# A change to a kernel

A Trainium2 kernel in raw Bass. Each change is traced through the code before it is run; then its result is given, and at the end why.

## The inputs

From the reference program:

~~~python
D_MODEL = 2048
BATCH = 1
SEQ = 256
DEPTH = 1
DEC_BATCH = 8
DEC_SEQ = 8
PAST_LEN = 2048
PAGE_SIZE = 128
MIX_WIDTH = D_MODEL
POOL_WIDTH = MIX_WIDTH // 2
POOL_WINDOWS = (2, 4, 8, 16)
POOL_GROUPS = len(POOL_WINDOWS)
POOL_GROUP_DIM = POOL_WIDTH // POOL_GROUPS
POOL_CACHE = max(POOL_WINDOWS) - 1
HG_WIDTH = MIX_WIDTH - POOL_WIDTH
HG_HEAD_DIM = 128
HG_HEADS = HG_WIDTH // HG_HEAD_DIM
CHUNK = 16
D_FF = ((8 * D_MODEL // 3 + 255) // 256) * 256
IN_COLS = POOL_WIDTH + 4 * HG_WIDTH
EPS = 1e-6
kernel_name = "hybrid_pool_hgrn2_decode_step"
_drawn_inputs = setup_inputs
def setup_inputs(seed: int = 0) -> dict:
    key = jax.random.key(seed)
    ks = jax.random.split(key, 20)
    nrm = lambda k, s, sc: jax.random.normal(k, s, jnp.float32) * sc
    return {
        "x_prompt": nrm(ks[0], (BATCH, SEQ, D_MODEL), 1.0),
        "x_sample": nrm(ks[1], (DEC_BATCH, DEC_SEQ, D_MODEL), 1.0),
        "cache_pool": nrm(ks[2], (DEPTH, DEC_BATCH, POOL_CACHE, POOL_WIDTH), 1.0),
        "state_hgrn": nrm(ks[3], (DEPTH, DEC_BATCH, HG_HEADS, HG_HEAD_DIM, HG_HEAD_DIM), 0.3),
        "lb_param": nrm(ks[4], (DEPTH + 1, HG_WIDTH), 0.1),
        "norm1": 1.0 + nrm(ks[5], (DEPTH, D_MODEL), 0.02),
        "w_in": nrm(ks[6], (DEPTH, D_MODEL, IN_COLS), D_MODEL ** -0.5),
        "w_pool": nrm(ks[7], (DEPTH, POOL_GROUPS, POOL_GROUP_DIM, POOL_GROUP_DIM), POOL_GROUP_DIM ** -0.5),
        "pool_scale": 1.0 + nrm(ks[8], (DEPTH, POOL_WIDTH), 0.02),
        "hg_norm": 1.0 + nrm(ks[9], (DEPTH, HG_WIDTH), 0.02),
        "w_o": nrm(ks[10], (DEPTH, MIX_WIDTH, D_MODEL), MIX_WIDTH ** -0.5),
        "norm2": 1.0 + nrm(ks[11], (DEPTH, D_MODEL), 0.02),
        "w_gate": nrm(ks[12], (DEPTH, D_MODEL, D_FF), D_MODEL ** -0.5),
        "w_up": nrm(ks[13], (DEPTH, D_MODEL, D_FF), D_MODEL ** -0.5),
        "w_down": nrm(ks[14], (DEPTH, D_FF, D_MODEL), D_FF ** -0.5),
        "norm_f": 1.0 + nrm(ks[15], (D_MODEL,), 0.02),
    }
def setup_inputs(seed=0):
    import zlib
    import numpy as np
    out = dict(_drawn_inputs(seed))
    spreads = {}
    factors = {'pool_scale': 5.481, 'hg_norm': 7.692, 'norm2': 4.665, 'norm_f': 2.739}
    for name, (base, spread) in spreads.items():
        noise = np.random.default_rng([zlib.crc32(name.encode()), seed]).standard_normal(out[name].shape)
        drawn = base * np.exp(spread * noise) if base else spread * noise
        out[name] = __import__('jax').numpy.asarray(drawn.astype(out[name].dtype))
    for name, factor in factors.items():
        out[name] = (out[name] * factor).astype(out[name].dtype)
    return out
~~~

## The kernel

This version passes the check below. Parts that the changes do not touch are left out, as marked.

~~~python
from contextlib import ExitStack
import concourse.bass as bass
from concourse import mybir
F32 = mybir.dt.float32
F32R = mybir.dt.float32r
BF16 = mybir.dt.bfloat16
U32 = mybir.dt.uint32
ALU = mybir.AluOpType
ACT = mybir.ActivationFunctionType
MUL, ADD, SUB = ALU.mult, ALU.add, ALU.subtract
P = 128
D = 2048
KD = D // P
HD = D // 2
TP, NB, TS = 256, 8, 8
NS = NB * TS
HB, HS = NB // 2, NS // 2
N = TP + NS
CH = 128
NC = TP // CH
PW = 1024
WINDOWS = (2, 4, 8, 16)
NG = len(WINDOWS)
GC = PW // NG
CACHE = max(WINDOWS) - 1
HEADS = 8
FF = 5632
KF = FF // P
BLOCKS = 4
KB = KF // BLOCKS
# ... lines 31 to 34 left out
C_ID = 0
# ... lines 36 to 41 left out
U0 = 0
H0 = PW // P
# ... lines 44 to 46 left out
PER_BLOCK = 2 * KB + KD
# ... lines 48 to 67 left out
def hybrid_kernel(nc, cache_pool, state_hgrn, w_in, w_pool, w_o, w_gate, w_up, w_down,
# ... lines 69 to 75 left out
    with ctx:
        def keep(name, shape, dt=F32):
            return ctx.enter_context(nc.sbuf_tensor(name, shape, dt))
        def region(stack, tensors):
            return [stack.enter_context(nc.sbuf_tensor(n, s, d)) for n, s, d in tensors]
# ... lines 81 to 83 left out
        def sem(name):
            return ctx.enter_context(nc.semaphore(name))
        x1 = keep("x_res", [P, KD, N])
# ... lines 87 to 94 left out
        ones = keep("ones_mat", [P, P])
# ... lines 96 to 102 left out
        ystat = keep("y_stat", [P, 4, 3])
# ... lines 104 to 106 left out
        wp, cache_t, st_new = passing([
# ... lines 108 to 111 left out
        zg, sg, zu, hid, sq, acc = passing([(n, [P, N], F32) for n in ("zg", "sg", "zu", "hid", "sq", "acc")])
# ... lines 113 to 115 left out
        with ExitStack() as st:
            region(st, [("pad_ffn", [P, 10 * N], F32)])
            yp, ys = region(st, [("y_prompt", [P, KD, TP], F32), ("y_samples", [P, KD, NS], F32)])
# ... lines 119 to 124 left out
        km = region(early, [(f"km{l}", [P, CH], F32) for l in range(LP)])
        ks = [kx0[:, TP:N]] + [t[:, :] for t in region(early, [(f"ks{l}", [P, NS], F32) for l in range(1, LS + 1)])]
        UW = CACHE + TP + NB * (CACHE + TS)
# ... lines 128 to 133 stand in the diff
        vt, kt = region(late, [("vt", [P, 3, P], F32), ("kt", [P, 2, P], F32)])
        sc, scs = region(late, [("sc", [P, NC, CH], F32), ("scs", [P, P], F32)])
        s0, sn = region(late, [("s0", [P, NB, P], F32), ("sn", [P, NB, P], F32)])
        k3, v3 = region(late, [("k3", [P, 2, P], F32R), ("v3", [3 * HS, 2, P], F32R)])
        vm, = region(late, [("vm", [P, 2, HB, P], F32R)])
# ... lines 139 to 141 left out
        bank = [ctx.enter_context(nc.psum_tensor(f"bank{i}", [P, 512], F32)) for i in range(8)]
        zb, (SA, SB, SC, TV, TK, OT) = bank[:2], bank[2:]
        ident = cst[:, C_ID:C_ID + P]
# ... lines 145 to 152 left out
        raw_loaded = [sem("raw_loaded0"), sem("raw_loaded1")]
        hi_ready, lo_ready, piece_used, unit_read = (sem(n) for n in ("hi_ready", "lo_ready", "piece_used", "unit_read"))
        ident_loaded, masks_loaded, par_loaded, wp_loaded, cache_loaded, s0_loaded = (
            sem(n) for n in ("ident_loaded", "masks_loaded", "par_loaded", "wp_loaded",
                             "cache_loaded", "s0_loaded"))
        x_loaded = [sem(f"x_loaded{chunk}") for chunk in range(len(CHUNKS))]
        w_first = [sem(f"w_first{chunk}") for chunk in range(len(CHUNKS))]
        w2_loaded = [sem("w2_loaded0"), sem("w2_loaded1")]
        first_hi, first_lo, w3_loaded = (sem(n) for n in ("first_hi", "first_lo", "w3_loaded"))
        fill_done, lb_max, lb_exp, lb_ready = (
            sem(n) for n in ("fill_done", "lb_max", "lb_exp", "lb_ready"))
        dve_link, newton_step = sem("dve_link"), sem("newton_step")
# ... lines 165 to 173 stand in the diff
            sem(n) for n in ("zf_tanh", "f_ready", "prod_ready", "q_ready", "qr_ready", "qm_ready", "kx_ready",
                             "km_ready"))
        v_tr, k_tr, vt_ready, kt_ready, vm_ready, sc_mm, sc_put, put_go = (
            sem(n) for n in ("v_tr", "k_tr", "vt_ready", "kt_ready", "vm_ready", "sc_mm", "sc_put", "put_go"))
        v3_hi, v3_lo, k3_lo = (sem(n) for n in ("v3_hi", "v3_lo", "k3_lo"))
        st_mm, s1_ready, s2_ready, s2_stored, sdec_ready, sn_mm, sn_ready, sn_stored = (
            sem(n) for n in ("st_mm", "s1_ready", "s2_ready", "s2_stored", "sdec_ready", "sn_mm", "sn_ready", "sn_stored"))
        o_mm, o_squared, o_std, o_rec, o_scaled, o_back = (
            sem(n) for n in ("o_mm", "o_squared", "o_std", "o_rec", "o_scaled", "o_back"))
        g_act, gated, gm_hi, gm_lo, oss_fill, qm_zero = (
            sem(n) for n in ("g_act", "gated", "gm_hi", "gm_lo", "oss_fill", "qm_zero"))
# ... lines 185 to 193 stand in the diff
                eng.wait_ge(semaphore, value)
        HALF = ((0, 8), (8, 16))
        def first_raw(chunk):
            both = raw[:, :, :].rearrange("p s x -> p (s x)")[:, 2 * CHUNKS[chunk][0] * P:2 * CHUNKS[chunk][1] * P]
            return both.rearrange("p (k u c) -> p k u c", u=2, c=P)
# ... lines 199 to 205 stand in the diff
            m, m0 = n // 2 ** (level + 1), t0 // 2 ** (level + 1)
            return tl[level][:, m0:m0 + m, lo:lo + 2].unsqueeze(3).to_broadcast([P, m, 2, 2 ** level])
        def prod_in(level, which):
# ... lines 209 to 232 left out
            return ap.rearrange("p (m a j) -> p m a j", a=2, j=2 ** level)[:, :, 1, :]
        def kept(u):
            return xsq[:, 12 + u, :]
# ... lines 236 to 249 stand in the diff
                          w_first_two[:, k0:k1, :]).then_inc(w_first[chunk], 16)
        @block.sync
        def _(sp):
# ... lines 253 to 264 left out
            sp.dma_start(cst[:, C_ID:C_ID + P], consts[:, C_ID:C_ID + P]).then_inc(ident_loaded, 16)
            sp.wait_ge(first_lo, 4)
            for p, tiles in enumerate(HALF):
                pool_tile(2, 0, tiles).then_inc(w2_loaded[p], 16)
            sp.wait_ge(first_lo, len(CHUNKS))
            pool_tile(3, 1).then_inc(w3_loaded, 16)
            sp.dma_start(cache_t[:, :], cache_pool[0].rearrange("b t c -> (b t) c")).then_inc(cache_loaded, 16)
            sp.dma_start(cst[:, C_AI:C_END], consts[:, C_AI:C_END]).then_inc(masks_loaded, 16)
            for n in range(U0 + 4, H0):
                sp.wait_ge(lo_ready, 2 * n - 6)
                pool_tile(n, n % 2).then_inc(raw_loaded[n % 2], 16)
                if n == U0 + 4:
                    sp.dma_start(wp[:, :, :, :], w_pool[0].rearrange("g (k p) d -> p g k d", p=P)).then_inc(wp_loaded, 16)
            sp.dma_start(pool_sample[0, :, 0:CACHE - TS, :], cache_pool[0, :, TS:CACHE, :]).then_inc(out_done, 16)
# ... lines 279 to 284 left out
            with sp.Fori(0, BLOCKS) as b:
                with sp.Fori(0, KB) as j:
                    for k, view in enumerate((wg_v, wu_v)):
                        load(F0 + PER_BLOCK * b + 2 * j + k, k, view, (0, KD), (b * KB + j) * P)
# ... lines 289 to 298 stand in the diff
                     after_tile=None, own_bank=None, read=None, width=N):
                after(pe, unit_read, n - 1 if read is None else read)
                last_k = halves[1][1] - 1
                for p, (k0, k1) in enumerate(halves):
                    pe.wait_ge(hi_ready, 2 * n + p - 3)
                    pe.wait_ge(lo_ready, 2 * n + p - 3)
                    for k in range(k0, k1):
                        if tile_wait is not None:
                            tile_wait(k)
                        r_hi, r_lo = rhs(k)
                        cols = slice(k * P, (k + 1) * P)
                        out = (zb[par_] if own_bank is None else own_bank)[:, 0:width]
                        pe.matmul(out, whi[:, par_, cols], r_hi, start=(k == 0), stop=False)
                        pe.matmul(out, whi[:, par_, cols], r_lo, start=False, stop=False)
                        last = pe.matmul(out, wlo[:, par_, cols], r_hi, start=False, stop=(k == last_k))
                        if k == k1 - 1:
                            last.then_inc(piece_used, 1)
                        if after_tile is not None:
                            after_tile(k)
                    if between[p] is not None:
                        between[p]()
            def a_rhs(k):
# ... lines 321 to 333 left out
            for k in range(KD):
                pe.wait_ge(ahi_ready, k + 1)
                pe.wait_ge(alo_ready, k + 1)
                cols = slice(k * P, (k + 1) * P)
# ... lines 338 to 350 left out
            def rms_first():
                pe.wait_ge(fill_done, 3)
                pe.wait_ge(xsq_dve, 5)
                pe.matmul(TK[:, 0:N], ones[:, :], xsq[:, 0, :], start=True, stop=True).then_inc(rms_sum, 1)
            def cache_tiles(g):
# ... lines 356 to 358 left out
                for c in range(2):
                    cols = slice((2 * g + c) * P, (2 * g + c + 1) * P)
                    last = pe.transpose(OT[:, c * P:c * P + NB * CACHE], cache_t[:, cols],
                                        ident[0:NB * CACHE, 0:NB * CACHE])
                last.then_inc(cache_tr, 1)
            def pool_states(g):
                pe.wait_ge(tails_ready, g + 1)
                after(pe, st_copied, g)
                for c in range(2):
# ... lines 368 to 381 stand in the diff
                    cache_tiles(0)
                    rms_first()
            def fourth_end():
                cache_tiles(2)
# ... lines 386 to 396 stand in the diff
            unit(U0 + 3, 1, a_rhs, between=(None, lambda: cache_tiles(1)), after_tile=spread_rms, own_bank=TV, read=0)
            pe.wait_ge(first_kept, 1)
            unit(U0 + 4, 0, a_rhs, between=(None, fourth_end), read=0)
# ... lines 400 to 406 stand in the diff
                pe.transpose(TK[:, 0:P], kp[:, 0:CH], ident)
                pe.transpose(TK[:, P:TP], kp[:, CH:TP], ident)
                pe.transpose(TK[0:NS, TP:TP + P], ks[LS], ident).then_inc(k_tr, 1)
                pe.wait_ge(mp_lo_s, HEADS)
# ... lines 411 to 487 left out
                last.then_inc(sn_mm, 1)
            def rec_back(r):
                pe.wait_ge(o_scaled, r + 1)
# ... lines 491 to 497 stand in the diff
                unit(n, par_, a_rhs, between=(None, lambda: rec_scores(r, n)))
            def state_and_out(n, par_, r):
                unit(n, par_, a_rhs, between=(lambda: rec_state(r), lambda: rec_out(r)))
# ... lines 501 to 508 left out
            def part_of(j, k0, k1, used=0):
                for k in range(k0, k1):
                    if k % 8 == 0:
                        pe.wait_ge(hi_ready, 2 * (O0 + j) + k // 8 - 3)
                        pe.wait_ge(lo_ready, 2 * (O0 + j) + k // 8 - 3)
                    r_hi, r_lo = m_rhs(k)
                    cols = slice(k * P, (k + 1) * P)
                    out = zb[j][:, 0:N]
                    pe.matmul(out, whi[:, j, cols], r_hi, start=(k == 0), stop=False)
                    pe.matmul(out, whi[:, j, cols], r_lo, start=False, stop=False)
                    last = pe.matmul(out, wlo[:, j, cols], r_hi, start=False, stop=(k == KD - 1))
                if used:
                    last.then_inc(piece_used, used)
            own = KD - 1
            pe.wait_ge(unit_read, O0 - 1)
            pe.wait_ge(mp_lo_s, HEADS)
            pe.wait_ge(gm_hi, HEADS - 1)
            pe.wait_ge(gm_lo, HEADS - 1)
            part_of(0, 0, 8, used=1)
            rec_state(HEADS - 1)
# ... lines 529 to 541 stand in the diff
            def a2_tile(k):
                pe.wait_ge(h2_hi, k + 1)
                pe.wait_ge(h2_lo, k + 1)
            def rms_second():
                pe.wait_ge(x1_acc, KD)
                pe.matmul(TV[:, 0:N], ones[:, :], acc[:, :], start=True, stop=True).then_inc(stat_mm, 1)
            def ffn(b, first, final):
                n0 = F0 + PER_BLOCK * b
                if first:
                    unit(n0, 0, a_rhs, between=(rms_second, None), tile_wait=a2_tile)
# ... lines 552 to 555 left out
                nd = n0 + 2 * KB
# ... lines 557 to 559 left out
                unit(nd, 0, h_rhs, HALF_D, tile_wait=h_tile)
# ... lines 561 to 564 left out
                if final:
                    def prompt_rhs(k):
                        return h_hi[:, k, 0:TP], h_lo[:, k, 0:TP]
                    def sample_products(u, k0, k1):
# ... lines 569 to 571 left out
                        if k1 == KB:
                            last.then_inc(tail_mm, 1)
# ... lines 574 to 581 left out
                    pe.wait_ge(x2_acc, KD - 1)
                    prompt_squares(acc, True)
                    pe.wait_ge(last_sq, 1)
                    prompt_squares(sq, False).then_inc(stat_mm, 1)
# ... lines 586 to 592 stand in the diff
                    pe.matmul(TK[0:NS, 0:1], sq[:, TP:N], pick[:, 2:3], start=False, stop=False)
                    pe.wait_ge(last_sq, 3)
                    pe.matmul(TK[0:NS, 0:1], zu[:, 0:NS], pick[:, 2:3], start=False, stop=True).then_inc(stat_mm, 1)
                    pe.wait_ge(y_diag, 2)
                    pe.matmul(OT[:, 0:NS], ones[0:NS, :], zg[0:NS, TP:N], start=True, stop=True).then_inc(y_spread, 1)
# ... lines 598 to 602 left out
        def _(act):
            def split_hi(n, par_, halves=HALF):
                act.wait_ge(raw_loaded[par_], 8 * (n - par_) - 16)
                for p, tiles in enumerate(halves):
                    hi_piece(n, par_, p, tiles)
# ... lines 608 to 615 left out
            def square(k0):
# ... lines 617 to 650 left out
            for u in range(2):
                act.wait_ge(piece_used, 2 * u + 2)
                act.activation(kept(u), zb[u][:, 0:N], ACT.Copy).then_inc(first_kept, 1)
# ... lines 654 to 656 left out
            act.activation(xsq[:, 1, :], TK[:, 0:N], ACT.Sqrt, bias=epst[:, 0:1], scale=1.0 / D).then_inc(rms_std, 1)
            act.activation(xsq[:, 2, :], TK[:, 0:N], ACT.Identity, bias=epst[:, 0:1], scale=1.0 / D).then_inc(rms_mean, 1)
            def tail_copy(g):
                act.wait_ge(unit_read, U0 + 2 * g + 2)
                act.wait_ge(cache_in, g + 1)
                after(act, st_tr, g)
                for c in range(2):
                    row = uu[:, g % 2, c, :]
                    act.activation(tails[:, c, 0:NS].rearrange("p (b t) -> p b t", b=NB),
                                   row[:, CACHE + TP:UW].rearrange("p (b t) -> p b t", b=NB)[:, :, CACHE:CACHE + TS],
                                   ACT.Copy)
                    last = act.activation(tails[:, c, NS:], row[:, TP:TP + CACHE], ACT.Copy)
                last.then_inc(tails_ready, 1)
# ... lines 670 to 675 stand in the diff
                    act.wait_ge(pool_mm, j + 1)
                    act.activation(bp_hi[:, j, :], bk[:, 0:N], ACT.Copy, scale=pcol("pool_scale", j)).then_inc(mp_hi_s, 1)
# ... lines 678 to 681 left out
            act.activation(lbt[:, 1:3, :], lbt[:, 1:3, :], ACT.Exp).then_inc(lb_exp, 1)
            tail_copy(1)
# ... lines 684 to 700 stand in the diff
                after(act, kx_ready, (LP + 1) * h)
                after(act, qr_ready, (LP + 1) * h)
                act.wait_ge(zf_tanh, h + 1)
                act.activation(tl[0][:, :, 1:3], zf[:, :].rearrange("p (m a) -> p m a", a=2), ACT.Identity,
                               bias=lbt[:, 3, bass.ds(h, 1)], scale=lbt[:, 5, bass.ds(h, 1)]).then_inc(f_ready, 1)
# ... lines 706 to 718 left out
            def rec_tokens(r):
# ... lines 720 to 722 left out
                sample_rows(k3, TK, (0, 2)).then_inc(kt_ready, 1)
# ... lines 724 to 764 left out
            def gate_split(h):
                act.wait_ge(gated, h + 1)
                act.activation(bh_hi[:, h, :], ga[:, :], ACT.Copy).then_inc(gm_hi, 1)
# ... lines 768 to 783 left out
            state_copy(NG - 1)
            act.wait_ge(st_copied, NG)
            act.dma_start(pool_sample[0, :, CACHE - TS:CACHE, :], st_new[0:NS, :]).then_inc(out_done, 16)
# ... lines 787 to 798 stand in the diff
            with act.Fori(0, HEADS - 1) as i:
                turn(H0 + 4 * i + 4, i + 1, i)
                split_hi(H0 + 4 * i + 8, 0)
# ... lines 802 to 813 left out
            def h2_part(j):
                act.wait_ge(unit_read, O0 + j + 1)
                act.activation(a_hi[:, j, :], x1[:, j, :], ACT.Copy, scale=pcol("norm2", j)).then_inc(h2_hi, 1)
# ... lines 817 to 830 left out
            def ffn(b, first, final):
# ... lines 832 to 849 left out
                nd = n0 + 2 * KB
                def y_prompt(j):
                    act.wait_ge(unit_read, nd + j + 1)
                    act.activation(yp[:, j, :], x1[:, j, 0:TP], ACT.Copy, scale=pcol("norm_f", j)).then_inc(yg_ready, 1)
                def y_sample(j):
                    act.activation(ys[:, j, :], x1[:, j, TP:N], ACT.Copy, scale=pcol("norm_f", j)).then_inc(yg_ready, 1)
                def y_part(j):
                    y_prompt(j)
                    y_sample(j)
                if not final:
# ... lines 860 to 862 left out
                    split_hi(nd + KD - 1, 1, HALF_D)
                    split_hi(nd + KD, 0)
                else:
# ... lines 866 to 898 stand in the diff
            def link(ins):
                links[0] += 1
# ... lines 901 to 905 left out
            def lo_piece(n, par_, p, tiles):
                dve.wait_ge(hi_ready, 2 * n + p - 3)
                cols = slice(tiles[0] * P, tiles[1] * P)
# ... lines 909 to 921 left out
            def split_rest(out_lo, src, out_hi):
                return dve.tensor_tensor(out_lo, src, out_hi.bitcast(F32), SUB)
# ... lines 924 to 986 left out
            dve.wait_ge(pad_zero, 1)
            def u_part(ft):
# ... lines 989 to 998 left out
                dve.tensor_tensor(row[:, CACHE + TP:UW].rearrange("p (b t) -> p b t", b=NB)[:, :, CACHE:CACHE + TS],
                                  z[:, TP:N].rearrange("p (b t) -> p b t", b=NB),
                                  rbc[:, TP:N].rearrange("p (b t) -> p b t", b=NB), MUL).then_inc(unit_read, 1)
            def pool_means(g):
# ... lines 1003 to 1009 stand in the diff
                for c in range(2):
                    def seqs(ap):
                        return ap[:, c, CACHE + TP:UW].rearrange("p (b t) -> p b t", b=NB)[:, :, CACHE:CACHE + TS]
                    dve.scalar_tensor_tensor(out=pooled[:, c, TP:N].rearrange("p (b t) -> p b t", b=NB),
                                             in0=seqs(win), scalar=inv, in1=seqs(uu[:, g % 2]), op0=MUL, op1=SUB)
                dve.scalar_tensor_tensor(out=pooled[:, :, 16:TP], in0=win[:, :, CACHE + 16:CACHE + TP], scalar=inv,
                                         in1=uu[:, g % 2, :, CACHE + 16:CACHE + TP], op0=MUL, op1=SUB)
# ... lines 1017 to 1022 stand in the diff
                    dve.wait_ge(mp_hi_s, j + 1)
                    dve.scalar_tensor_tensor(out=bp_lo[:, j, :], in0=bk[:, 0:N], scalar=pcol("pool_scale", j),
                                             in1=bp_hi[:, j, :].bitcast(F32), op0=MUL, op1=SUB).then_inc(mp_lo_s, 1)
# ... lines 1026 to 1030 left out
            u_part(3)
            dve.wait_ge(masks_loaded, 16)
            lo_piece(U0 + 5, 1, 1, HALF[1])
# ... lines 1034 to 1050 stand in the diff
                after(dve, sdec_ready, h)
                after(dve, kx_ready, (LP + 1) * h)
                for l in range(LP):
# ... lines 1054 to 1058 left out
            def queries(h):
# ... lines 1060 to 1064 left out
                for l in range(LP):
                    n = N if l < LS - 1 else TP
                    dve.wait_ge(qr_ready, (LP + 1) * h + l + 1)
                    if l == LS - 1:
                        dve.tensor_tensor(qm[:, :].rearrange("p (b t) -> p b t", t=QSTEP)[:, :, 0:TS]
                                          .rearrange("p b (a j) -> p b a j", a=2),
                                          blocks_of(qr[l][:, TP:N], l, NS), times(l, NS, 0, TP), MUL).then_inc(qm_ready, 1)
# ... lines 1072 to 1116 left out
            def rec_sample_state(r):
                dve.wait_ge(sn_mm, r + 1)
                dve.wait_ge(sdec_ready, r + 1)
                for i, bk in enumerate((SA, SB)):
                    part = sn[:, 4 * i:4 * i + 4, :]
# ... lines 1122 to 1132 left out
            def rec_gate(r, src):
# ... lines 1134 to 1137 left out
                own = ga[:, TP:N].rearrange("p (g t) -> p g t", t=2 * TS)
                dve.scalar_tensor_tensor(out=own, in0=samples, scalar=pcol("hg_norm", r), in1=own,
                                         op0=MUL, op1=MUL).then_inc(gated, 1)
            def gate_lo(r):
                dve.wait_ge(gm_hi, r + 1)
                split_rest(bh_lo[:, r, :], ga[:, :], bh_hi[:, r, :]).then_inc(gm_lo, 1)
# ... lines 1144 to 1146 left out
            def turn(n, h, r):
# ... lines 1148 to 1160 left out
                queries(h)
                dve.wait_ge(o_back, r + 1)
                rec_gate(r, turned_bank())
# ... lines 1164 to 1172 stand in the diff
            split_lo(H0 + 3, 1)
# ... lines 1174 to 1189 stand in the diff
            scaled(O0 - 1, 1, zf[:, :]).then_inc(unit_read, 1)
            rec_scores(HEADS - 1)
            rec_sample_lo(HEADS - 1)
# ... lines 1193 to 1200 left out
            def mixed_sum(j, k):
                done(O0 + j)
                dve.tensor_tensor(x1[:, j, :], x1[:, j, :], zb[k][:, 0:N], ADD).then_inc(unit_read, 1)
            def mixed_lo(j):
                dve.wait_ge(h2_hi, j + 1)
                dve.scalar_tensor_tensor(out=a_lo[:, j, :], in0=x1[:, j, :], scalar=pcol("norm2", j),
                                         in1=a_hi[:, j, :].bitcast(F32), op0=MUL, op1=SUB).then_inc(h2_lo, 1)
# ... lines 1208 to 1217 left out
            def ffn(b, first, final):
# ... lines 1219 to 1246 left out
                nd = n0 + 2 * KB
# ... lines 1248 to 1272 left out
            dve.wait_ge(x2_acc, KD - 1)
            dve.tensor_tensor(sq[:, 0:TP], x1[:, KD - 1, 0:TP], x1[:, KD - 1, 0:TP], MUL).then_inc(last_sq, 1)
            def factors(rows, cols, nth):
                dve.wait_ge(rms_std, 2 + nth)
                y = ystat[rows, 2, cols]
                link(dve.reciprocal(y, ystat[rows, 0, cols]))
                dve.wait_ge(y_mean, nth)
# ... lines 1280 to 1311 stand in the diff
        @block.gpsimd
        def _(pool):
            for q in range(2):
                last = pool.memset(uu[:, q, :, 0:CACHE], 0.0)
            last.then_inc(pad_zero, 1)
            pool.wait_ge(newton_step, 3)
            for l in range(LP + 1):
                last = pool.memset(tl[l][:, :, :], 1.0)
            last.then_inc(t_ones, 1)
            steps = 0
            for g, w in enumerate(WINDOWS):
                pool.wait_ge(unit_read, U0 + 2 * g + 2)
                pool.wait_ge(cache_in, g + 1)
                after(pool, pooled_ready, g)
                src, dst, spare, first = uu[:, g % 2], wa, wb, 1
                span = 1
                while span < w:
# ... lines 1329 to 1331 left out
                    if span < w:
                        ins.then_inc(win_step, 1)
# ... lines 1334 to 1337 left out
                    src, dst, spare, first = dst, spare, dst, first + span
# ... lines 1339 to 1346 left out
            def keys(h):
# ... lines 1348 to 1356 left out
                for l in range(LP):
# ... lines 1358 to 1360 left out
                    pool.tensor_tensor(km[l][:, :].rearrange("p (m a j) -> p a m j", a=2, j=2 ** l),
                                       left_halves(src[:, :], l), one, MUL).then_inc(km_ready, 1)
# ... lines 1363 to 1373 left out
                    if l < LS:
                        last = pool.tensor_tensor(blocks_of(ks[l + 1], l, NS), blocks_of(ks[l], l, NS),
                                                  times(l, NS, 2, TP), MUL)
                    last.then_inc(kx_ready, 1)
# ... lines 1378 to 1383 stand in the diff
                rec_sample(h)
            pool.wait_ge(gm_lo, HEADS)
            pool.memset(acc[:, :], 0.0).then_inc(acc_zero, 1)
            pool.wait_ge(acc_zero, 1)
            with pool.Fori(0, KD) as j:
                pool.wait_ge(unit_read, O0 + j + 1)
                pool.tensor_tensor(sq[:, :], x1[:, j, :], x1[:, j, :], MUL).then_inc(x1_sq, 1)
                pool.wait_ge(x1_sq, j + 1)
                pool.tensor_tensor(acc[:, :], acc[:, :], sq[:, :], ADD).then_inc(x1_acc, 1)
                pool.wait_ge(x1_acc, j + 1)
            pool.wait_ge(stat_mm, 1)
            pool.memset(acc[:, :], 0.0).then_inc(acc_zero, 1)
            pool.wait_ge(acc_zero, 2)
            nd = F0 + PER_BLOCK * (BLOCKS - 1) + 2 * KB
            def x2_squares(j, width=N):
                pool.wait_ge(unit_read, nd + j + 1)
                tile = x1[:, j, 0:width] if width < N else x1[:, j, :]
                pool.tensor_tensor(sq[:, 0:width], tile, tile, MUL).then_inc(x2_sq, 1)
                pool.wait_ge(x2_sq, j + 1)
                pool.tensor_tensor(acc[:, 0:width], acc[:, 0:width], sq[:, 0:width], ADD).then_inc(x2_acc, 1)
                pool.wait_ge(x2_acc, j + 1)
            with pool.Fori(0, KD // 2 - 1) as i:
# ... lines 1406 to 1411 stand in the diff
    import numpy as np
    import concourse.bacc as bacc
# ... lines 1414 to 1432 left out
~~~

## The check

Each version is built for the chip and then run in the instruction-level simulator with its race detector on. The run must end, and the outputs must be finite and agree with the reference within bounds. A version can fail by a data race, a semaphore race, a deadlock, NaN or inf, wrong values, a read of memory that it has not written, or a refusal by the build. The simulator fills memory that was never written with NaN and refuses most reads of bytes that still belong to an earlier tile.

## Change 1, to the kernel above

~~~diff
--- before.py
+++ after.py
@@ -128,6 +128,11 @@
         uu, wa, wb, pooled, tails = passing([
             ("uu", [P, 2, 2, UW], F32), ("wa", [P, 2, UW], F32), ("wb", [P, 2, UW], F32), ("pooled", [P, 2, N], F32),
             ("tails", [P, 2, NS + CACHE], F32)])
+        with ExitStack() as st:
+            region(st, [(n, [P, 2, w], F32) for n, w in (("pad_uu", 2 * UW), ("pad_wa", UW), ("pad_wb", UW), ("pad_pooled", N),
+                                                         ("pad_tails", NS + CACHE))])
+            po_hi, po_lo, wp_hi, wp_lo = region(st, [(n, [P, 2, w], F32R) for n, w in (
+                ("po_hi", N), ("po_lo", N), ("wp_hi", GC), ("wp_lo", GC))])
         late = ExitStack()
         vv, = region(late, [("vv", [P, N], F32)])
         tm, qm = region(late, [("tm", [P, 3, P], F32), ("qm", [P, NB * QSTEP], F32)])
@@ -165,9 +170,9 @@
         xsq_act, xsq_dve, first_kept, rms_sum, rms_mean, rms_std, stat_mm = (
             sem(n) for n in ("xsq_act", "xsq_dve", "first_kept", "rms_sum", "rms_mean", "rms_std", "stat_mm"))
         ahi_ready, alo_ready = (sem(n) for n in ("ahi_ready", "alo_ready"))
-        t_ones, tails_ready, sc_zero, acc_zero, pad_zero, cache_tr, cache_in, win_step, win_ready, fix_ready, pooled_ready = (
-            sem(n) for n in ("t_ones", "tails_ready", "sc_zero", "acc_zero", "pad_zero", "cache_tr", "cache_in", "win_step", "win_ready", "fix_ready",
-                             "pooled_ready"))
+        t_ones, tails_ready, sc_zero, qm_clear, acc_zero, pad_zero, cache_tr, cache_in, win_step, win_ready, fix_ready, pooled_ready, po_hi_s, po_lo_s = (
+            sem(n) for n in ("t_ones", "tails_ready", "sc_zero", "qm_clear", "acc_zero", "pad_zero", "cache_tr", "cache_in", "win_step", "win_ready", "fix_ready",
+                             "pooled_ready", "po_hi_s", "po_lo_s"))
         pool_mm, mp_hi_s, mp_lo_s, st_tr, st_copied, out_done = (
             sem(n) for n in ("pool_mm", "mp_hi_s", "mp_lo_s", "st_tr", "st_copied", "out_done"))
         zf_tanh, f_ready, prod_ready, q_ready, qr_ready, qm_ready, kx_ready, km_ready = (
@@ -185,9 +190,9 @@
         x1_sq, x1_acc, h2_hi, h2_lo = (sem(n) for n in ("x1_sq", "x1_acc", "h2_hi", "h2_lo"))
         ffn_mean, gate_act, hid_ready, hid_hi, hid_lo = (
             sem(n) for n in ("ffn_mean", "gate_act", "hid_ready", "hid_hi", "hid_lo"))
-        yg_ready, x2_sq, x2_acc, last_sq, y_mean, y_scaled, y_diag, y_spread, tail_mm, tail_read = (
+        yg_ready, x2_sq, x2_acc, last_sq, y_mean, y_scaled, y_diag, y_spread, tail_mm, tail_read, spread_kept, pool_scaled = (
             sem(n) for n in ("yg_ready", "x2_sq", "x2_acc", "last_sq", "y_mean", "y_scaled", "y_diag", "y_spread", "tail_mm",
-                             "tail_read"))
+                             "tail_read", "spread_kept", "pool_scaled"))
         block = ctx.enter_context(nc.Block())
         def after(eng, semaphore, value):
             if not isinstance(value, int) or value > 0:
@@ -199,7 +204,8 @@
         def side_by_side(w, chunk):
             return w[:, :, CHUNKS[chunk][0] * P:CHUNKS[chunk][1] * P].rearrange("p u (k c) -> p k u c", c=P)
         HALF_D = ((0, 8), (8, KB))
-        Y_PIECES = ((0, 2), (2, 4), (4, 7), (7, 10), (10, 13), (13, 16))
+        DVE_PIECES = ((0, 2), (2, 4), (4, 6), (6, 8), (8, 10))
+        POOL_PIECES = ((10, 12), (12, 14), (14, 16))
         def blocks_of(ap, level, n):
             return ap[:, 0:n].rearrange("p (m a j) -> p m a j", a=2, j=2 ** level)
         def times(level, n, lo, t0=0):
@@ -236,14 +242,10 @@
         def load_x(eng, chunk):
             k0, k1 = CHUNKS[chunk]
             eng.dma_start(x1[:, k0:k1, :], x_turned[:, k0:k1, :]).then_inc(x_loaded[chunk], 16)
-        def store_turned(eng, first):
-            for i in range(first, len(Y_PIECES), 2):
-                a, b = Y_PIECES[i]
-                eng.wait_ge(y_scaled, i + 1)
-                eng.dma_start(yp_turned[:, a:b, :], yp[:, a:b, :]).then_inc(out_done, 16)
-            a, b = HALF[first]
-            eng.wait_ge(y_scaled, len(Y_PIECES) + first + 1)
-            eng.dma_start(ys_turned[:, a:b, :], ys[:, a:b, :]).then_inc(out_done, 16)
+        def store_prompt(eng, scaled_by, nth, piece):
+            a, b = piece
+            eng.wait_ge(scaled_by, nth)
+            eng.dma_start(yp_turned[:, a:b, :], yp[:, a:b, :]).then_inc(out_done, 16)
         def first_weights(eng, chunk):
             k0, k1 = CHUNKS[chunk]
             eng.dma_start(raw[:, :, :].rearrange("p s x -> p (s x)").rearrange("p (k c) -> p k c", c=2 * P)[:, k0:k1, :],
@@ -289,10 +291,16 @@
                 with sp.Fori(0, KD // 2) as j:
                     for k in range(2):
                         load(F0 + 2 * KB + PER_BLOCK * b + 2 * j + k, k, wd_v, (b * KB, KB), (2 * j + k) * P)
-            store_turned(sp, 0)
+            for i, piece in enumerate(DVE_PIECES):
+                store_prompt(sp, y_scaled, i + 1, piece)
+                if 0 < i < 1 + len(POOL_PIECES):
+                    store_prompt(sp, pool_scaled, i, POOL_PIECES[i - 1])
+            for i, (a, b) in enumerate(HALF):
+                sp.wait_ge(y_scaled, len(DVE_PIECES) + i + 1)
+                sp.dma_start(ys_turned[:, a:b, :], ys[:, a:b, :]).then_inc(out_done, 16)
             sp.wait_ge(s2_stored, 16 * HEADS)
             sp.wait_ge(sn_stored, 16 * HEADS)
-            sp.wait_ge(out_done, 16 * (3 + len(Y_PIECES) + len(HALF)))
+            sp.wait_ge(out_done, 16 * (3 + len(DVE_PIECES) + len(POOL_PIECES) + len(HALF)))
         @block.tensor
         def _(pe):
             def unit(n, par_, rhs, halves=HALF, between=(None, None), tile_wait=None,
@@ -368,14 +376,16 @@
                     last = pe.transpose(TK[0:NS + CACHE, c * P:(c + 1) * P], tails[:, c, :], ident)
                 last.then_inc(st_tr, 1)
             def pool_product(g):
-                pe.wait_ge(wp_loaded, 16)
-                pe.wait_ge(pooled_ready, g + 1)
+                pe.wait_ge(po_hi_s, 2 * g + 2)
+                pe.wait_ge(po_lo_s, 2 * g + 2)
                 for ct, bk in enumerate((SA, SB)):
                     if g >= 1:
                         pe.wait_ge(mp_lo_s, 2 * (g - 1) + ct + 1)
+                    cols = slice(ct * P, (ct + 1) * P)
                     for kc in range(2):
-                        last = pe.matmul(bk[:, 0:N], wp[:, g, kc, ct * P:(ct + 1) * P], pooled[:, kc, :],
-                                         start=(kc == 0), stop=(kc == 1))
+                        pe.matmul(bk[:, 0:N], wp_hi[:, kc, cols], po_hi[:, kc, :], start=(kc == 0), stop=False)
+                        pe.matmul(bk[:, 0:N], wp_hi[:, kc, cols], po_lo[:, kc, :], start=False, stop=False)
+                        last = pe.matmul(bk[:, 0:N], wp_lo[:, kc, cols], po_hi[:, kc, :], start=False, stop=(kc == 1))
                     last.then_inc(pool_mm, 1)
             def spread_rms(k):
                 if k == 9:
@@ -386,11 +396,10 @@
                 pool_states(0)
             def fifth_end():
                 pool_states(1)
-                pool_product(0)
             def sixth_mid():
                 cache_tiles(3)
+                pool_product(0)
             def sixth_end():
-                pool_product(1)
                 pool_states(2)
             pe.wait_ge(fill_done, 3)
             unit(U0 + 2, 0, a_rhs, own_bank=SC, read=0)
@@ -400,7 +409,7 @@
             pe.wait_ge(first_kept, 2)
             unit(U0 + 5, 1, a_rhs, between=(None, fifth_end), read=0)
             unit(U0 + 6, 0, a_rhs, between=(sixth_mid, sixth_end))
-            unit(U0 + 7, 1, a_rhs, between=(None, lambda: pool_product(2)))
+            unit(U0 + 7, 1, a_rhs, between=(lambda: pool_product(1), None))
             def rec_scores(r, n):
                 pe.wait_ge(kx_ready, (LP + 1) * (r + 1))
                 after(pe, k3_lo, r)
@@ -491,7 +500,10 @@
                 pe.transpose(OT[:, 0:P], tm[:, 0, :], ident)
                 pe.transpose(OT[:, P:TP], tm[:, 1, :], ident)
                 pe.transpose(OT[:, TP:TP + P], tm[:, 2, :], ident).then_inc(o_back, 1)
-            unit(H0, 0, a_rhs, between=(lambda: pool_states(NG - 1), None))
+            def first_head_mid():
+                pool_states(NG - 1)
+                pool_product(2)
+            unit(H0, 0, a_rhs, between=(first_head_mid, None))
             unit(H0 + 1, 1, a_rhs)
             unit(H0 + 2, 0, a_rhs, between=(lambda: pool_product(NG - 1), None))
             def scored_late(n, par_, r):
@@ -529,13 +541,13 @@
             part_of(0, 8, own)
             rec_out(HEADS - 1)
             pe.wait_ge(unit_read, O0)
-            part_of(1, 0, 10)
+            part_of(1, 0, 7)
             rec_back(HEADS - 1)
-            part_of(1, 10, own)
+            part_of(1, 7, 13)
             pe.wait_ge(gm_hi, HEADS)
             pe.wait_ge(gm_lo, HEADS)
             part_of(0, own, KD, used=1)
-            part_of(1, own, KD, used=2)
+            part_of(1, 13, KD, used=2)
             with pe.Fori(1, KD // 2) as i:
                 for k in range(2):
                     unit(O0 + 2 * i + k, k, m_rhs)
@@ -586,7 +598,8 @@
                     sample_products(0, 5, KB)
                     sample_products(1, 0, 3)
                     pe.wait_ge(y_diag, 1)
-                    pe.matmul(SC[:, 0:TP], ones[:, :], zg[:, 0:TP], start=True, stop=True).then_inc(y_spread, 1)
+                    for bk in (SC, zb[0]):
+                        pe.matmul(bk[:, 0:TP], ones[:, :], zg[:, 0:TP], start=True, stop=True).then_inc(y_spread, 1)
                     sample_products(1, 3, KB)
                     pe.matmul(TK[0:NS, 0:1], acc[:, TP:N], pick[:, 2:3], start=True, stop=False)
                     pe.wait_ge(last_sq, 2)
@@ -670,6 +683,12 @@
             def state_copy(g):
                 act.wait_ge(st_tr, g + 1)
                 act.activation(st_new[:, g * TP:(g + 1) * TP], TK[0:NS + CACHE, 0:TP], ACT.Copy).then_inc(st_copied, 1)
+            def pool_split(g):
+                act.wait_ge(wp_loaded, 16)
+                after(act, pool_mm, 2 * g)
+                act.activation(wp_hi[:, :, :], wp[:, g, :, :], ACT.Copy).then_inc(po_hi_s, 1)
+                act.wait_ge(pooled_ready, g + 1)
+                act.activation(po_hi[:, :, :], pooled[:, :, :], ACT.Copy).then_inc(po_hi_s, 1)
             def pool_hi(g):
                 for ct, bk in enumerate((SA, SB)):
                     j = 2 * g + ct
@@ -684,17 +703,19 @@
             cache_copy(2)
             state_copy(0)
             split_hi(U0 + 6, 0)
+            pool_split(0)
             act.wait_ge(raw_loaded[1], 8 * (U0 + 6) - 16)
             hi_piece(U0 + 7, 1, 0, HALF[0])
             state_copy(1)
-            pool_hi(0)
             hi_piece(U0 + 7, 1, 1, HALF[1])
             tail_copy(2)
             cache_copy(3)
+            pool_hi(0)
+            pool_split(1)
+            state_copy(2)
             split_hi(U0 + 8, 0)
             pool_hi(1)
-            state_copy(2)
-            pool_hi(2)
+            pool_split(2)
             def forget(h, n):
                 act.wait_ge(unit_read, n + 1)
                 act.activation(zf[:, :], zf[:, :], ACT.Tanh, scale=0.5).then_inc(zf_tanh, 1)
@@ -787,12 +808,14 @@
             act.dma_start(pool_prompt[0, 0], st_new[NS:NS + CACHE, :]).then_inc(out_done, 16)
             act.wait_ge(t_ones, 1)
             act.activation(warm[:, 0:1], epst[:, 0:1], ACT.Silu)
+            pool_hi(2)
             forget(0, H0)
             split_hi(H0 + 2, 0)
+            pool_split(NG - 1)
             silu_q(0, H0 + 1)
             split_hi(H0 + 3, 1)
             pool_hi(NG - 1)
-            act.wait_ge(sc_zero, 1)
+            act.wait_ge(sc_zero, 5)
             act.dma_start(s0[:, :, :], state_hgrn[0, :, 0, :, :].rearrange("b k v -> k b v")).then_inc(s0_loaded, 16)
             split_hi(H0 + 4, 0)
             act.wait_ge(out_done, 48)
@@ -866,33 +889,40 @@
                     act.wait_ge(s2_stored, 16 * HEADS)
                     act.wait_ge(sn_stored, 16 * HEADS)
                     split_hi(nd + 1, 1, HALF_D)
+                    split_hi(nd + 2, 0, HALF_D)
                     y_part(0)
                     act.activation(warm[:, 1:2], epst[:, 0:1], ACT.Sqrt)
-                    split_hi(nd + 2, 0, HALF_D)
-                    y_part(1)
                     with act.Fori(1, KD // 2 - 1) as j:
                         split_hi(nd + 2 * j + 1, 1, HALF_D)
+                        y_part(2 * j - 1)
+                        split_hi(nd + 2 * j + 2, 0, HALF_D)
                         y_part(2 * j)
-                        split_hi(nd + 2 * j + 2, 0, HALF_D)
-                        y_part(2 * j + 1)
                     split_hi(nd + KD - 1, 1, HALF_D)
+                    y_part(KD - 3)
                     y_prompt(KD - 2)
                     y_prompt(KD - 1)
                     act.wait_ge(stat_mm, 2)
                     act.activation(ystat[:, 0, 0:2], TV[:, 0:2], ACT.Sqrt, bias=epst[:, 0:1]).then_inc(rms_std, 1)
                     act.activation(ystat[:, 1, 0:2], TV[:, 0:2], ACT.Identity, bias=epst[:, 0:1]).then_inc(y_mean, 1)
-                    for u in range(2):
+                    def sample_square(u, square):
                         act.wait_ge(tail_read, u + 1)
-                        y_sample(KD - 2 + u)
+                        act.activation(square, x1[:, KD - 2 + u, TP:N], ACT.Square).then_inc(last_sq, 1)
+                    sample_square(0, sq[:, TP:N])
+                    act.wait_ge(y_spread, 2)
+                    act.activation(sg[:, 0:TP], zb[0][:, 0:TP], ACT.Copy).then_inc(spread_kept, 1)
+                    y_sample(KD - 2)
+                    sample_square(1, zu[:, 0:NS])
+                    y_sample(KD - 1)
                     act.wait_ge(stat_mm, 3)
                     act.activation(ystat[0:NS, 0, 2:3], TK[0:NS, 0:1], ACT.Sqrt, bias=epst[0:NS, 0:1]).then_inc(rms_std, 1)
                     act.activation(ystat[0:NS, 1, 2:3], TK[0:NS, 0:1], ACT.Identity, bias=epst[0:NS, 0:1])\
                        .then_inc(y_mean, 1)
+                    act.wait_ge(newton_step, 3 * (HEADS + 4))
+                    act.activation(zg[0:NS, TP:N], ident[0:NS, 0:NS], ACT.Copy, scale=ystat[0:NS, 2, 2:3]).then_inc(y_diag, 1)
             ffn(0, True, False)
             with act.Fori(1, BLOCKS - 1) as b:
                 ffn(b, False, False)
             ffn(BLOCKS - 1, False, True)
-            store_turned(act, 1)
         @block.vector
         def _(dve):
             links = [0]
@@ -1003,7 +1033,8 @@
                 win = (wa, wb, wa, wb)[g]
                 inv = 1.0 / WINDOWS[g]
                 dve.wait_ge(win_ready, g + 1)
-                after(dve, pool_mm, 2 * g)
+                after(dve, po_hi_s, 2 * g)
+                after(dve, po_lo_s, 2 * g)
                 dve.tensor_tensor(pooled[:, :, 0:16], win[:, :, CACHE:CACHE + 16],
                                   cst[:, C_IC + 16 * g:C_IC + 16 * g + 16].unsqueeze(1).to_broadcast([P, 2, 16]),
                                   MUL).then_inc(fix_ready, 1)
@@ -1017,6 +1048,11 @@
                 dve.wait_ge(fix_ready, g + 1)
                 dve.tensor_tensor(pooled[:, :, 0:16], pooled[:, :, 0:16], uu[:, g % 2, :, CACHE:CACHE + 16], SUB)\
                    .then_inc(pooled_ready, 1)
+            def pool_split(g):
+                dve.wait_ge(po_hi_s, 2 * g + 1)
+                dve.tensor_tensor(wp_lo[:, :, :], wp[:, g, :, :], wp_hi[:, :, :].bitcast(F32), SUB).then_inc(po_lo_s, 1)
+                dve.wait_ge(po_hi_s, 2 * g + 2)
+                split_rest(po_lo[:, :, :], pooled[:, :, :], po_hi[:, :, :]).then_inc(po_lo_s, 1)
             def pool_lo(g):
                 for ct, bk in enumerate((SA, SB)):
                     j = 2 * g + ct
@@ -1034,17 +1070,19 @@
             pool_means(0)
             u_part(4)
             split_lo(U0 + 6, 0)
+            pool_split(0)
             lo_piece(U0 + 7, 1, 0, HALF[0])
             pool_means(1)
-            pool_lo(0)
             u_part(5)
             lo_piece(U0 + 7, 1, 1, HALF[1])
             lower_bound()
+            pool_lo(0)
             u_part(6)
+            pool_split(1)
             split_lo(U0 + 8, 0)
+            pool_means(2)
             pool_lo(1)
-            pool_means(2)
-            pool_lo(2)
+            pool_split(2)
             u_part(7)
             def products(h):
                 dve.wait_ge(f_ready, h + 1)
@@ -1164,9 +1202,11 @@
                 gate_lo(r)
                 values(n + 2, 0)
             split_lo(H0 + 1, 1)
+            pool_lo(2)
             scaled(H0, 0, zf[:, :]).then_inc(unit_read, 1)
             split_lo(H0 + 2, 0)
             pool_means(NG - 1)
+            pool_split(NG - 1)
             dve.wait_ge(t_ones, 1)
             products(0)
             scaled(H0 + 1, 1, zq[:, :]).then_inc(unit_read, 1)
@@ -1174,16 +1214,12 @@
             pool_lo(NG - 1)
             dve.wait_ge(st_tr, NG)
             dve.wait_ge(pool_mm, 2 * NG)
-            dve.memset(sc[:, :, :], 0.0)
-            dve.memset(qm[:, :], 0.0)
-            dve.memset(vt[:, 2, :], 0.0)
-            dve.memset(k3[3 * HS:P, :, :].bitcast(F32), 0.0)
-            dve.memset(vm[3 * HS:P, :, :, :].bitcast(F32), 0.0)
-            dve.memset(scs[:, :], 0.0).then_inc(sc_zero, 1)
-            dve.wait_ge(sc_zero, 1)
+            dve.memset(qm[:, :], 0.0).then_inc(qm_clear, 1)
+            dve.wait_ge(qm_clear, 1)
             queries(0)
             values(H0 + 2, 0)
             split_lo(H0 + 4, 0)
+            dve.wait_ge(sc_zero, 5)
             with dve.Fori(0, HEADS - 1) as i:
                 turn(H0 + 4 * i + 4, i + 1, i)
                 split_lo(H0 + 4 * i + 8, 0)
@@ -1280,32 +1316,28 @@
                 newtons[0] = 3 * (HEADS + 1 + nth)
                 newton(y, ystat[rows, 1, cols], ystat[rows, 3, cols])
                 return y
-            def sample_tile(u, square):
+            def sample_tile(u):
                 dve.wait_ge(tail_mm, u + 1)
                 new = x1[:, KD - 2 + u, TP:N]
                 dve.tensor_tensor(new, new, (SA, SB)[u][:, 0:NS], ADD).then_inc(tail_read, 1)
-                dve.wait_ge(tail_read, u + 1)
-                dve.tensor_tensor(square, new, new, MUL).then_inc(last_sq, 1)
             def scale_prompt(i):
-                a, b = Y_PIECES[i]
+                a, b = DVE_PIECES[i]
                 dve.tensor_tensor(yp[:, a:b, :], yp[:, a:b, :], SC[:, 0:TP].unsqueeze(1).to_broadcast([P, b - a, TP]),
                                   MUL).then_inc(y_scaled, 1)
             y = factors(slice(0, P), slice(0, 2), 1)
             dve.tensor_tensor(zg[:, 0:TP].rearrange("p (c t) -> p c t", t=P), ident.unsqueeze(1).to_broadcast([P, 2, P]),
                               y.unsqueeze(2).to_broadcast([P, 2, P]), MUL).then_inc(y_diag, 1)
-            sample_tile(0, sq[:, TP:N])
+            sample_tile(0)
             dve.wait_ge(yg_ready, 2 * (KD - 2) + 2)
             dve.wait_ge(y_spread, 1)
-            for i in range(4):
+            for i in range(3):
                 scale_prompt(i)
-            sample_tile(1, zu[:, 0:NS])
+            sample_tile(1)
+            scale_prompt(3)
             scale_prompt(4)
-            y = factors(slice(0, NS), slice(2, 3), 2)
-            dve.tensor_tensor(zg[0:NS, TP:N], ident[0:NS, 0:NS], y.to_broadcast([NS, NS]), MUL).then_inc(y_diag, 1)
-            for i in range(5, len(Y_PIECES)):
-                scale_prompt(i)
+            factors(slice(0, NS), slice(2, 3), 2)
             dve.wait_ge(yg_ready, 2 * KD)
-            dve.wait_ge(y_spread, 2)
+            dve.wait_ge(y_spread, 3)
             for a, b in HALF:
                 dve.tensor_tensor(ys[:, a:b, :], ys[:, a:b, :], OT[:, 0:NS].unsqueeze(1).to_broadcast([P, b - a, NS]),
                                   MUL).then_inc(y_scaled, 1)
@@ -1378,6 +1410,12 @@
             pool.wait_ge(fill_done, 3)
             pool.wait_ge(masks_loaded, 16)
             keys(0)
+            pool.wait_ge(st_tr, NG)
+            pool.wait_ge(mp_lo_s, HEADS)
+            for n, part in enumerate((vt[:, 2, :], k3[3 * HS:P, :, :].bitcast(F32), sc[:, :, :], scs[:, :],
+                                      vm[3 * HS:P, :, :, :].bitcast(F32))):
+                pool.memset(part, 0.0).then_inc(sc_zero, 1)
+                pool.wait_ge(sc_zero, n + 1)
             rec_sample(0)
             with pool.Fori(1, HEADS) as h:
                 keys(h)
@@ -1406,6 +1444,11 @@
                 for k in range(2):
                     x2_squares(2 * i + k)
             x2_squares(KD - 2, TP)
+            pool.wait_ge(yg_ready, 2 * (KD - 2) + 2)
+            pool.wait_ge(spread_kept, 1)
+            for a, b in POOL_PIECES:
+                pool.tensor_tensor(yp[:, a:b, :], yp[:, a:b, :], sg[:, 0:TP].unsqueeze(1).to_broadcast([P, b - a, TP]),
+                                   MUL).then_inc(pool_scaled, 1)
 INS = ["cache_pool", "state_hgrn", "w_in", "w_pool", "w_o", "w_gate", "w_up", "w_down"]
 OUTS = [(P, KD, TP), (1, 1, CACHE, PW), (1, 1, HEADS, P, P), (1, NB, CACHE, PW), (1, NB, HEADS, P, P), (P, KD, NS)]
 def kernel(**inputs):
~~~

### Trace

1. The hunks, in order.
 - Memory: `po_hi`, `po_lo`, `wp_hi`, `wp_lo` (F32R) are placed behind pads shaped like `uu, wa, wb, pooled, tails`.
 - Semaphores: `qm_clear, po_hi_s, po_lo_s, spread_kept, pool_scaled`.
 - - Stores: `DVE_PIECES` (5) and `POOL_PIECES` (3) replace `Y_PIECES`, and every store of `yp` and `ys` moves to sp.
 - PE: `pool_product` becomes three F32R products per `kc`. Products 0, 1 and 2 move to unit 6 mid, unit 7 mid and unit H0 mid. `part_of(1, ...)` is cut at 7 and 13. The prompt spread goes to `SC` and `zb[0]`.
 - ACT: `pool_split` is added, `pool_hi` moves, `sc_zero` is awaited at 5, and the tail squares, the `sg` copy and the sample diagonal are new.
 - DVE: `pool_means` waits on the split semaphores, `pool_split` is added, five memsets leave, and the tail is reordered.
 - Pool: those five memsets, and three scalings of `yp`.

2. Bytes of the new buffers. UW = 15+256+8*23 = 455. The pads take 7280+3640+3640+2560+632 = 17752, which matches the old five buffers. The splits take 2560+2560+2048+2048, up to 26968. If `late` shares the base, vv through v3 end near 18.2 KB (QSTEP is unseen), and `vm` lies over part of `po_hi` and part of `po_lo`. Lines 139 to 141 and `passing` are left out, so the total and any later neighbour stay open.

3. Can the memset of `vm` hit `po_hi` while PE reads it? Pool waits `st_tr` NG and `mp_lo_s` 8. `mp_lo_s` 8 comes from `pool_lo(3)`, behind `mp_hi_s` 8, behind `pool_mm` 8, so every split product has finished. `k3` over `pooled` is covered too: ACT's and DVE's reads precede `po_hi_s` 8 and `po_lo_s` 8, which PE awaits. `sc`, `scs`, `vt` over `uu`/`wa`: DVE's `pool_means(3)` precedes `mp_lo_s` 8, and ACT's tail reads precede `st_tr` 4.

4. Readers of the zeroed parts. ACT waits `sc_zero` 5 before the `s0` DMA and its later token copies. DVE waits 5 before the `turn` loop. `qm` stays on DVE, with `qm_clear` between the memset and `queries(0)`. Partition start 96 with 32 rows is an ordinary SBUF operand, and no part is in PSUM, so GpSimd may write it.

5. Split counts, g = 0. ACT writes `wp_hi` (`po_hi_s` 1), waits `pooled_ready` 1, then writes `po_hi` (2). DVE waits 1 for `wp_lo` and 2 for `po_lo` (`po_lo_s` 2). PE waits 2 and 2, giving `pool_mm` 2. g = 1: ACT waits `pool_mm` 2 before overwriting, and DVE waits `po_hi_s` 3, which follows it, so `wp_lo` is safe too. g = 3: `pool_mm` 6, then 7 and 8. `pool_means(g)` waits both at 2g, so neither reader of `pooled` is overtaken. `wp[:, g, :, :]` and `wp_hi` are both [128,2,256].

6. Is there a cycle in units 5 to 7? ACT: split 6, `pool_split(0)` needs `pool_means(0)`, earlier on DVE. DVE `pool_split(0)` needs only that, then `pool_means(1)`, `u_part(5)`. ACT `state_copy(1)` needs `pool_states(1)` after unit 5. `tail_copy(2)` needs `unit_read` 6, from `u_part(5)`. `cache_copy(3)` needs unit 6 mid, where PE waits `unit_read` 5. `pool_hi(0)` needs product 0, whose `po_*` counts are in. DVE `pool_lo(0)` follows, then `u_part(6)` and `pool_split(1)`, matched by ACT's. `state_copy(2)` needs unit 6 end, with `st_copied` 2 already in. Nothing waits backwards.

7. Units 7 to 10. Product 1 needs `mp_lo_s` 1, 2 and splits 4, 4, all earlier. DVE `split_lo(8)` needs ACT's split 8, which comes before `pool_hi(1)`; `pool_means(2)` precedes `pool_lo(1)`, so ACT's `pool_split(2)` gets `pooled_ready` 3. H0 mid: product 2 needs 6, 6 and `mp_lo_s` 3, 4. ACT `pool_hi(2)` precedes `forget(0, H0)`, and DVE `pool_lo(2)` precedes `scaled(H0)`, the matching order. Unit H0+2 needs `unit_read` 9 from that scaling; product 3 needs `mp_lo_s` 5, 6 and splits 8, 8, all before DVE's `pool_lo(3)`. Pool's `keys(0)` uses `forget(0)` and `products(0)`, both earlier than the `sc_zero` waits. Some lines of `keys` and ACT 768 to 783 are unseen.

8. `part_of`. For j=1 the ranges are 0..7, 7..13, 13..16, so k=8 still meets its `hi_ready`/`lo_ready` wait, in the middle call. Heads for k=13, 14 are 5 and 6, covered by `gm_hi`/`gm_lo` 7; k=15 follows the waits on 8. `piece_used` still gets 1+1+2.

9. ACT's `y_part` calls: 0; then 1..12 for j = 1..6; then 13. That is 28 increments, and two `y_prompt` make 30 = 2*(KD-2)+2, which DVE and Pool await. Two samples make 32.

10. The tail as a cycle question. PE needs `y_diag` 1 from DVE after `factors` 1, then spreads to `SC` and `zb[0]` (`y_spread` 1, 2). `zb[0]` was last read by DVE's residual sums, earlier in DVE order. ACT squares tile 0 after `tail_read` 1, copies `zb[0]` to `sg` after `y_spread` 2, and squares tile 1 after `tail_read` 2. DVE reaches `sample_tile(1)` after three scalings that need only 30 and `y_spread` 1. PE then meets `last_sq` 3 and gives `stat_mm` 3. It drains.

11. Can increments from two engines mix? `last_sq` 1 is DVE's, and PE consumes it before `stat_mm` 2, which ACT awaits before adding 2 and 3. `y_diag` 2 is ACT's after `newton_step` 3*(8+4) = 36. The nth=2 factor starts at 3*(8+1+2) = 33, so three steps reach 36. The body of `newton` is unseen; Pool's wait on 3 at the start has the same meaning. PE awaits `y_diag` 2, and DVE awaits `y_spread` 3 for `OT`.

12. Reused bytes: `sg`, `zu[:, 0:NS]` and `sq[:, TP:N]` had DVE and Pool users, all before DVE's `x2_acc` wait and `tail_read`. The x2 square of tile KD-2 has width TP, leaving the sample columns free. `zg[0:NS, TP:N]` is apart from the prompt half.

13. Stores. DVE pieces give `y_scaled` 1..5, samples 6, 7; sp waits exactly these. `pool_scaled` 1..3 are awaited at i = 1, 2, 3. Pieces cover 0..10 and 10..16. `out_done` is 3+5+3+2 = 13 DMAs, as the final wait says. Pool reads SBUF `sg`, since the Trainium skill's PSUM page bars GpSimd from PSUM, and ACT's copy supplies it.

14. Weighing. The riskiest access is Pool's zeroing of `vm` over `po_hi`/`po_lo`, closed by `pool.wait_ge(mp_lo_s, HEADS)`. What remains open is the placement of the split buffers against unseen allocations. The printed lines show no fault, so the forecast is that it passes.

Verdict before the run: it passes the check (chance of passing: 85 in 100).

### Result

The version passed the check. It also gave the right result on a Trainium2 chip.

## Why change 1 passed

A near version failed with a data race:

~~~text
PsumBankConflict: PSUM bank conflict (core 0): Activation READ(bank4) and the earlier DVE READ(bank4) both use PSUM bank 4, partitions 0-31, and nothing orders them: the earlier instruction is DVE instruction #1194 and engine Activation is only synchronized with DVE instructions through #1191.
Prior Instruction I-5479 : DVE TensorTensor out=[dt.float32@y_prompt_set+1024:[[4096, 128], [1, 512]]] in=[dt.float32@y_prompt_set+1024:[[4096, 128], [1, 512]], dt.float32@bank4_set:[[512, 128], [0, 2], [1, 256]]] op=AluOpType.mult  update:S[y_scaled]++1
[cut]
~~~

From that version to this one:

~~~diff
--- before.py
+++ after.py
@@ -599,5 +599,6 @@
                     sample_products(1, 0, 3)
                     pe.wait_ge(y_diag, 1)
-                    pe.matmul(SC[:, 0:TP], ones[:, :], zg[:, 0:TP], start=True, stop=True).then_inc(y_spread, 1)
+                    for bk in (SC, zb[0]):
+                        pe.matmul(bk[:, 0:TP], ones[:, :], zg[:, 0:TP], start=True, stop=True).then_inc(y_spread, 1)
                     sample_products(1, 3, KB)
                     pe.matmul(TK[0:NS, 0:1], acc[:, TP:N], pick[:, 2:3], start=True, stop=False)
@@ -908,6 +909,6 @@
                         act.activation(square, x1[:, KD - 2 + u, TP:N], ACT.Square).then_inc(last_sq, 1)
                     sample_square(0, sq[:, TP:N])
-                    act.wait_ge(y_spread, 1)
-                    act.activation(sg[:, 0:TP], SC[:, 0:TP], ACT.Copy).then_inc(spread_kept, 1)
+                    act.wait_ge(y_spread, 2)
+                    act.activation(sg[:, 0:TP], zb[0][:, 0:TP], ACT.Copy).then_inc(spread_kept, 1)
                     y_sample(KD - 2)
                     sample_square(1, zu[:, 0:NS])
@@ -1337,5 +1338,5 @@
             factors(slice(0, NS), slice(2, 3), 2)
             dve.wait_ge(yg_ready, 2 * KD)
-            dve.wait_ge(y_spread, 2)
+            dve.wait_ge(y_spread, 3)
             for a, b in HALF:
                 dve.tensor_tensor(ys[:, a:b, :], ys[:, a:b, :], OT[:, 0:NS].unsqueeze(1).to_broadcast([P, b - a, NS]),
~~~

`SC` is `bank[4]`, since `zb` takes banks 0 and 1 and `SA, SB, SC` are 2, 3 and 4. DVE scales five `yp` pieces straight from `SC`, while ACT must copy the same factors to `sg` for Pool. The PE writes them twice, `for bk in (SC, zb[0])`. ACT waits `y_spread` 2 and reads `zb[0]` (bank 0), DVE waits 1 and reads `SC`, and the later sample spread becomes 3.

In the near version ACT waited `y_spread` 1 and copied `SC[:, 0:TP]`. DVE's `scale_prompt` waited on the same count, so both were free to read bank 4 together. The message names Activation READ(bank4) against DVE READ(bank4). The DVE output at offset 1024, 512 elements, is piece (4, 6), its third scaling. ACT was synchronized through #1191, likely `sample_tile(0)`'s add via `tail_read` 1; the third scaling is then #1194.

The deciding rule is in the message and the PSUM page of the Trainium skill alike: two engines may not access one bank and quadrant at once, reads against reads included. That page reports PSUM_COLLISION and mostly wrong data; the near version on a chip is not run.

PE rewrites `zb[0]` only after `y_diag` 1, which DVE gives after its residual sums, as far as printed.

The trace in hindsight. The forecast was right. Step 10 came nearest: it counts `y_spread` 1 and 2, sees both banks written, and asks about a cycle and the old reader of `zb[0]`. It never asks why two copies exist, that is, whether ACT and DVE may read one bank together. Step 13 explains `sg` only by GpSimd's lack of PSUM access, and step 14 puts the main risk at `vm`. Steps 2, 7, 11 and 12 rest partly on left-out lines or a guess: the placement, `keys`, the body of `newton`, and earlier users of `sg` and `zu`. The pass settles placement, counts and progress for this build, and the chip run gave the right result.

To carry over. When a change lets a second engine read a PSUM result that another engine already reads, check that the two reads are ordered or in different banks; a shared wait on the producing matmul does not order them.
